# A change to a kernel

A Trainium2 kernel in raw Bass. Each change is traced through the code before it is run; then its result is given, and at the end why.

## The inputs

From the reference program:

~~~python
D_MODEL = 1024
BATCH = 1
SEQ = 256
DEPTH = 2
MEM_LEN = 256
HEAD_DIM = 64
EPS = 1e-6
A_WIDTH = D_MODEL // 2
A_HEADS = A_WIDTH // HEAD_DIM
MOBA_BLOCK = 256
MOBA_TOPK = 3
MOBA_QCHUNK = 64
B_HEADS = 4
B_VW = D_MODEL // 4
B_DV = B_VW // B_HEADS
B_DK = B_DV // 2
B_KW = B_HEADS * B_DK
GATE_RANK = 16
GATE_TEMP = 16.0
GLA_CHUNK = 64
M_WIDTH = D_MODEL // 4
M_HEADS = 4
M_DH = M_WIDTH // M_HEADS
IN_SPLITS = (A_WIDTH, A_WIDTH, A_WIDTH, A_WIDTH,
             B_KW, B_KW, B_VW, B_VW, GATE_RANK,
             M_WIDTH, M_WIDTH)
IN_PROJ = sum(IN_SPLITS)
DEPTH_2 = 1
HG_HEADS = 8
HG_KDIM = 128
HG_VDIM = 128
HG_CHUNK = 64
HG_WIDTH_K = HG_HEADS * HG_KDIM
HG_WIDTH_V = HG_HEADS * HG_VDIM
MLA_HEADS = 8
MLA_Q_RANK = 384
MLA_KV_RANK = 256
MLA_NOPE = 128
MLA_ROPE = 64
MLA_VDIM = 128
MLA_QK_DIM = MLA_NOPE + MLA_ROPE
ROPE_THETA = 10000.0
Q_BLOCK = 128
N_BRANCH = 2
IN_COLS = sum(IN_SPLITS_2)
N_GROUPS = 8
EXPERTS_PER_GROUP = 8
TOP_K_IN_GROUP = 2
EXPERT_FF = 512
def setup_inputs(seed=0):
    out = dict(first_inputs(seed))
    for name, value in second_inputs(seed + 1).items():
        if name != "x":
            out[name + "_2"] = value
    return out
def setup_inputs(seed=0):
    import zlib
    import numpy as np
    out = dict(_drawn_inputs(seed))
    spreads = {}
    factors = {'g_pre': 4.266,
     'g_q_moba': 3.509,
     'g_k_moba': 7.122,
     'g_gla_out': 5.162,
     'g_mem': 8.0,
     'g_q_mem': 8.0,
     'g_k_mem': 7.326,
     'attn_norm_w_2': 3.013,
     'hg_out_norm_w_2': 21.8,
     'mla_q_norm_w_2': 8.0,
     'mla_kv_norm_w_2': 8.0,
     'router_group_b_2': 32.232,
     'router_expert_b_2': 46.352,
     'final_norm_w_2': 8.084,
     'hg_lower_bound_2': 4.0,
     'ffn_norm_w_2': 8.0,
     'router_group_w_2': 4.666,
     'router_expert_w_2': 4.92,
     'expert_w1_2': 4.604,
     'expert_w3_2': 4.298,
     'expert_w2_2': 4.328}
    for name, (base, spread) in spreads.items():
        noise = np.random.default_rng([zlib.crc32(name.encode()), seed]).standard_normal(out[name].shape)
        drawn = base * np.exp(spread * noise) if base else spread * noise
        out[name] = __import__('jax').numpy.asarray(drawn.astype(out[name].dtype))
    for name, factor in factors.items():
        out[name] = (out[name] * factor).astype(out[name].dtype)
    return out
~~~

## The kernel

This version passes the check below. Parts that the changes do not touch are left out, as marked.

~~~python
from collections import deque
from contextlib import ExitStack, nullcontext
import concourse.bass as bass
from concourse import mybir
F32 = mybir.dt.float32
I32 = mybir.dt.int32
F32R = mybir.dt.float32r
ALU = mybir.AluOpType
ACTF = mybir.ActivationFunctionType
AXX = mybir.AxisListType.X
D = 1024
NE = 64
CAP = 32
EPS = 1e-6
# ... lines 15 to 30 left out
EXP_LN = "natural_log_exp_and_others"
SILU = "silu_and_others"
# ... lines 33 to 50 left out
class Book:
    def __init__(self):
        self.value, self.count, self.dry = {}, {}, True
    def mark(self, sem, *names):
        n = self.count[sem.name] = self.count.get(sem.name, 0) + 1
        self.newest = (sem, n)
        for k in names:
            if self.dry:
                assert k not in self.value, k
                self.value[k] = (sem, n)
            else:
                assert self.value[k] == (sem, n), k
        return sem
    def also(self, *name):
        if self.dry:
            assert name not in self.value, name
            self.value[name] = self.newest
    def at(self, *name):
        return (None, 0) if self.dry else self.value[name]
    def ever(self, *name):
        return (None, 0) if self.dry else self.value.get(name, (None, 0))
# ... lines 72 to 75 left out
        self.e, self.met = e, {}
    def wait_ge(self, sem, value):
        if sem is not None and self.met.get(sem.name, 0) < value:
            self.met[sem.name] = value
            self.e.wait_ge(sem, value)
class Nothing:
    def then_inc(self, sem, by):
        return self
# ... lines 84 to 88 left out
    def value_load(self, ap):
        return 0
    def If(self, what):
        return nullcontext()
# ... lines 93 to 142 left out
def order_of_work(uses):
    P = Plan()
    add, get, put = P.add, P.get, P.put
    P.pieces = []
    P.ends = {}
# ... lines 148 to 156 left out
    last = len(uses) - 2
# ... lines 158 to 194 left out
        P.ends[u] = ("whole", u)
# ... lines 196 to 217 left out
        B = get()
# ... lines 219 to 264 left out
    def heads(l, what, bs):
# ... lines 266 to 274 left out
        def turned(t):
# ... lines 276 to 434 left out
        B = get()
        add("spread", B)
        put(B)
    def group(half):
# ... lines 439 to 446 left out
        for t in range(2):
# ... lines 448 to 452 left out
            def turned(t=t):
# ... lines 454 to 474 left out
    def compressed(what, n):
# ... lines 476 to 487 left out
        def turned(t):
# ... lines 489 to 497 left out
    def up_projections():
# ... lines 499 to 501 left out
        for half in range(2):
# ... lines 503 to 511 left out
            for t in range(2):
# ... lines 513 to 516 left out
                def turned(t=t, nt=nt, half=half):
# ... lines 518 to 593 left out
        live, before = [], None
# ... lines 595 to 651 left out
    def ends():
# ... lines 653 to 667 left out
        def turned():
            if len(P.pool) < 2:
                return False
            A, B = get(), get()
# ... lines 672 to 682 left out
        A, B = get(), get()
# ... lines 684 to 693 left out
def program(nc, A, out, cap=CAP):
    with ExitStack() as ctx:
        def sem(n):
            return ctx.enter_context(nc.semaphore(n))
# ... lines 698 to 702 left out
        flagi = ctx.enter_context(nc.sbuf_tensor("flagi", [1, 1], I32))
        posi = ctx.enter_context(nc.sbuf_tensor("posi", [128, 2], I32))
        def mem(kb, cols):
            a = int(kb * 256)
            return arena[:, a:a + cols]
        banks = [ctx.enter_context(nc.psum_tensor(f"ps{i}", [128, 512], F32)) for i in range(8)]
        def ps(B):
            return banks[B[0]]
        slots = [mem(16 * i, 4096) for i in range(7)]
# ... lines 712 to 719 left out
        xk = oG
        done_ = oG
# ... lines 722 to 773 left out
        fw = cst[:, 128:1152]
# ... lines 775 to 777 left out
        CT = [mem(176 + i, 256) for i in range(2)]
        H1s, H3s = mem(178, 512), mem(180, 512)
        hid = [mem(182, 128), mem(182.5, 128)]
        sil = [mem(183, 128), mem(183.5, 128)]
        Ys = mem(184, 1024)
# ... lines 783 to 786 left out
        cov = mem(197.5, 128).rearrange("p (t e) -> p t e", t=2)
# ... lines 788 to 801 left out
        SS = {n: sm(2) for n in (0, "mem", 1, 2, "cq", "ckv")}
# ... lines 803 to 809 left out
        guess = {what: (sm(n), sm(n)) for what, n in (("row", 2), ("heads", 16), ("gla", 4), ("hg", 4), ("c", 2))}
        sm_at[0] = 0
        SS[3], SS["end"] = sm(2), sm(2)
        guess["late"] = sm(2), sm(2)
        gmx, ohg, es, emx, s8, before_g, before_e = sm(2), t2(8), t2(8), sm(2), t2(8), t2(8), t2(8)
        gx, gs, den, c8 = t2(8), sm(2), sm(2), t2(8)
        ends = sm(4)
# ... lines 817 to 822 left out
        s_cst, s_x, s_mem, s_pk = sem("s_cst"), sem("s_xl"), sem("s_ml"), sem("s_pk")
        s_first = [sem("s_first0"), sem("s_first1")]
        s_lb, s_wr, s_fw, s_out = sem("s_lb"), sem("s_wr"), sem("s_fw"), sem("s_out")
        s_gu = [sem("s_gu0"), sem("s_gu1")]
        s_w = [sem(f"s_w{i}") for i in range(7)]
        f_w = [sem(f"f_w{i}") for i in range(3)]
        s_last = [sem("s_last0"), sem("s_last1")]
        pe_mult, pe_turn, pe_full, pe_prob, pe_lin = (sem(n) for n in ("pe_mult", "pe_turn", "pe_full", "pe_prob", "pe_lin"))
        pe_moe, pe_x = sem("pe_moe"), sem("pe_x")
        act_hi, act_turned, act_out, act_norm, act_prob, act_lin = (
            sem(n) for n in ("act_hi", "act_turned", "act_out", "act_norm", "act_prob", "act_lin"))
        act_moe = sem("act_moe")
# ... lines 835 to 842 stand in the diff
        mark, at, ever = book.mark, book.at, book.ever
        NU = len(uses)
        def slot_of(u):
            s = 6 if u == NU - 1 else u % 2
            return slots[s][:, 0:uses[u][2] * uses[u][3]].rearrange("p (k n) -> p k n", k=uses[u][2])
        def landed(u, k=0):
# ... lines 849 to 855 left out
        def expert_slot(m):
            k = 8 if m % 3 < 2 else 4
            return slots[RING[m % 7]].rearrange("p (k n) -> p k n", k=k)
# ... lines 859 to 867 left out
        def turned(n, k2):
# ... lines 869 to 882 left out
        def in_runs(ap, n):
            return ap.rearrange("p (c k) -> p c k", k=n)
# ... lines 885 to 900 left out
        acc = [[banks[0], banks[1]], [banks[2], banks[3]]]
        B4, B5, B6, B7 = banks[4:8]
        FIRST = (0, 2, 4, 6, 1, 3, 5, 7)
        first_banks = banks[0], banks[1], banks[2], B7
        def tensor(e):
            w = Waits(e)
            def room(B):
                b, n = B
                w.wait_ge(*ever("outA", b, n - 1))
                w.wait_ge(*ever("outV", b, n - 1))
# ... lines 911 to 914 left out
            for kind, *s in plan.steps:
                if kind == "mult":
# ... lines 917 to 921 left out
                    for j, (t, c0, n, B, o) in enumerate(jobs):
                        if first and o == 0:
                            room(B)
                        last = j == len(jobs) - 1 or jobs[j + 1][3] != B
# ... lines 926 to 1106 left out
                elif kind == "qn":
                    u, half, h, B = s
                    W = slot_of(u)
# ... lines 1110 to 1119 left out
                elif kind == "qp":
                    u, half, t, nt, B = s
                    W = slot_of(u)
# ... lines 1123 to 1127 left out
                elif kind == "kn":
                    u, h, B = s
                    W = slot_of(u)
# ... lines 1131 to 1140 left out
                elif kind == "mla v":
                    u, t, half, B = s
                    W = slot_of(u)
# ... lines 1144 to 1200 left out
                elif kind == "turn x":
# ... lines 1202 to 1205 left out
                    for t in range(2):
                        w.wait_ge(*at("new x", 2, k0 // 4, t))
                        for k in range(4):
                            i = e.transpose(ps((A_, B)[k // 2])[:, k % 2 * 256 + t * 128:k % 2 * 256 + t * 128 + 128],
                                            xk[:, t, (k0 + k) * 128:(k0 + k) * 128 + 128], ident)
# ... lines 1211 to 1223 left out
                elif kind == "end":
                    book.also("end", s[0], "pe")
# ... lines 1226 to 1230 left out
            def scales(g):
                B = banks[3][:, 0:256] if g == 0 else B7[:, 256:512]
# ... lines 1233 to 1239 left out
            def gather(g, n, k):
                B = first_banks[n % 4][:, 0:256] if g == 0 else B7[:, 256:512]
                for half in range(2):
                    for t in range(2):
                        w.wait_ge(*at("glo", half, t))
                if g == 0:
                    w.wait_ge(*at("ranks out"))
                    if n >= 4:
# ... lines 1248 to 1254 stand in the diff
                        i = e.matmul(B, o[:, t, k * 128:k * 128 + 128], OH[:, t].rearrange("p e s -> p (e s)"),
                                     start=t == 0 and o is ghi, stop=t == 1 and o is glo)
                i.then_inc(mark(pe_x, ("in x", g, k)), 1)
            def up(ex, which):
                q = ex % 8 * 32
                B = (B4, B5)[which]
                m = 3 * ex + which
                Wn, Xs = expert_slot(m), XS[ex // 8 % 2]
                w.wait_ge(*expert_landed(m))
                if ex:
                    w.wait_ge(*at("ys", ex - 1, which))
                for i in range(2):
                    for j in range(4):
                        k = 2 * j + i
                        w.wait_ge(*at("x", ex // 8, k))
                        o = e.matmul(B[32 * j:32 * j + 32, :], Xs[:, k, q:q + 32], Wn[:, k, :], start=i == 0, stop=i == 1)
                o.then_inc(mark(pe_moe, ("up", ex, which), ("expert", m)), 1)
            def combine(ex, h):
                w.wait_ge(*at("ct", ex))
                w.wait_ge(*at("ys", ex, h))
                for t in range(2):
                    i = e.matmul(acc[t][h][:, :], CT[ex % 2][:, t * 128:t * 128 + 128], Ys[:, h * 512:h * 512 + 512],
# ... lines 1277 to 1284 stand in the diff
                w.wait_ge(*at("hid", ex))
                w.wait_ge(*((s_last[h], 16) if ex == NE - 1 else expert_landed(m)))
                w.wait_ge(*at("h", ex, h))
                for j in range(4):
                    i = e.matmul(B[32 * j:32 * j + 32, :], hid[ex % 2][:, 32 * j:32 * j + 32], W2[:, j, h * 512:h * 512 + 512],
                                 start=True, stop=True)
# ... lines 1291 to 1321 stand in the diff
                    w.wait_ge(*at("hid", 0))
# ... lines 1323 to 1347 stand in the diff
                        if n:
                            w.wait_ge(fv_hid, n)
                        W = slots[i].rearrange("p (k n) -> p k n", k=8)
                        for k in range(8):
                            o = e.matmul(B[:, :], hT[:, k, t * 128:t * 128 + 128], W[:, k, :], start=k == 0, stop=k == 7)
                    o.then_inc(fp_up, 1)
                    w.wait_ge(fv_hid, n + 1)
                    if n:
                        w.wait_ge(fv_turned, n)
                    for j in range(4):
# ... lines 1358 to 1384 stand in the diff
            def use(want):
                if want != table[0]:
                    table[0] = want
                    e.preload_act_table_set(want)
            def run(o, i, f, scale=1.0, **more):
                if f in TABLES:
                    use(TABLES[f])
                return e.activation(o, i, f, scale=scale, **more)
            def copy(o, i, scale=1.0):
                return e.activation(o, i, ACTF.Copy, scale=scale)
            def phase(n):
                for q in ("pe", "act", "dve"):
                    w.wait_ge(*at("end", n, q))
            def root(what, width, *key):
                ms, r0 = (o[:, 0:width] for o in guess[what])
                use(EXP_LN)
                w.wait_ge(*at("ms", *key))
                run(r0, ms, ACTF.Ln).then_inc(mark(act_norm), 1)
                w.wait_ge(*book.newest)
                run(r0, r0, ACTF.Exp, scale=-0.5).then_inc(mark(act_norm, ("r0", *key)), 1)
            def squared(B, sq, heads, dim, *key):
                w.wait_ge(*ever("F", sq[0], sq[1], sq[2] - 1))
                w.wait_ge(*ever("FA", sq[0], sq[1], sq[2] - 1))
# ... lines 1408 to 1411 left out
                run(o, i, ACTF.Square).then_inc(mark(act_norm, ("squared", *key)), 1)
            for kind, *s in plan.steps:
                if kind == "stats sum":
                    n, = s
                    if n in (0, "mem"):
                        w.wait_ge(*((s_x, 16) if n == 0 else (s_mem, 16)))
                        run(oG[:, 0, :], (x if n == 0 else memx)[:, 0, :], ACTF.Square, accum_out=SS[n][:, 0:1]).then_inc(
# ... lines 1419 to 1421 left out
                elif kind == "turn":
# ... lines 1423 to 1425 left out
                    _, gain, hi, lo = turned(n, k2)
# ... lines 1427 to 1433 left out
                    if gain is None:
                        o = copy(hi, i)
                    else:
                        copy(hi[:, 0, :], i[:, 0, :], scale=gain[:, 0:1])
                        o = copy(hi[:, 1, :], i[:, 1, :], scale=gain[:, 1:2])
# ... lines 1439 to 1459 left out
                elif kind == "decay log":
# ... lines 1461 to 1465 left out
                    w.wait_ge(*ever("F", *sq[1][0:2], sq[1][2] - 1))
                    run(az, z, ACTF.Abs).then_inc(mark(act_norm), 1)
# ... lines 1468 to 1485 left out
                            copy(mv_[l][:, t, :], ps(bs[t])[:, 256:512], scale=SS["mem"][:, t:t + 1]).then_inc(
                                mark(act_out, ("V", "mem", l, t)), 1)
# ... lines 1488 to 1514 left out
                elif kind == "turn k":
# ... lines 1516 to 1521 left out
                    copy(dst[:, :, t * 128:t * 128 + 128], ps(B)[:, 0:n * 128].rearrange("p (j s) -> p j s", j=n),
                         scale=g8[what, l] if (what, l) in g8 else p(gain)).then_inc(mark(act_turned, ("qkT", what, l, t), ("outA", *B)), 1)
# ... lines 1524 to 1537 left out
                    src = ps(B) if a[0] == "mem" else place(a, i, "S")[0]
# ... lines 1539 to 1548 left out
                elif kind in ("gla exp", "hg exp"):
                    if kind == "gla exp":
                        l, t, DX, B, E = s
                        scale = 1.0 / 16.0
                    else:
                        g, t, h4, B, E = s
                        scale = 1.0
# ... lines 1556 to 1614 left out
                elif kind == "residual":
                    l, half, bs = s
                    cs = slice(half * 512, half * 512 + 512)
                    for t in range(2):
                        w.wait_ge(*at("new x", l, half, t))
                        run(ntb[t] if l == 2 else oG[:, t, cs], (xk if l == 2 else x)[:, t, cs], ACTF.Square,
                            accum_out=squares[:, 2 * half + t:2 * half + t + 1]).then_inc(
# ... lines 1622 to 1648 left out
                elif kind == "spread":
                    B, = s
                    w.wait_ge(*at("in", *B))
                    copy(spread, ps(B)[:, 0:256]).then_inc(mark(act_out, ("spread",), ("outA", *B)), 1)
# ... lines 1653 to 1658 left out
                elif kind == "i out":
                    half, bs = s
                    w.wait_ge(*at("r2", 2))
                    for t in range(2):
                        w.wait_ge(*at("in", *bs[t]))
                        copy(v[:, t, half * 512:half * 512 + 512], ps(bs[t])[:, :], scale=R2[2][:, t:t + 1]).then_inc(
# ... lines 1665 to 1673 left out
                elif kind == "c sq":
                    what, bs, sq = s
                    n = 384 if what == "cq" else 256
                    for t in range(2):
                        w.wait_ge(*at("in", *bs[t]))
                        w.wait_ge(*ever("F", *sq[t][0:2], sq[t][2] - 1))
                        w.wait_ge(*ever("FA", *sq[t][0:2], sq[t][2] - 1))
                        run(sqb[sq[t][1]][:, 0:n], ps(bs[t])[:, 0:n], ACTF.Square, accum_out=SS[what][:, t:t + 1]).then_inc(
# ... lines 1682 to 1684 left out
                elif kind == "turn ckv":
# ... lines 1686 to 1688 left out
                    copy(kpT[:, t * 128:t * 128 + 128], ps(B)[:, 256:384]).then_inc(
                        mark(act_turned, ("kp", t), ("outA", *B)), 1)
                elif kind == "qn":
# ... lines 1692 to 1695 left out
                    copy(qnT[:, half * 4 + h:half * 4 + h + 2, :].rearrange("p h s -> p (h s)"), ps(B)[:, :],
                         scale=192.0 ** -0.5).then_inc(mark(act_out, ("qn", half * 4 + h), ("outA", *B)), 1)
                elif kind == "turn qp":
                    half, t, nt, B = s
                    w.wait_ge(*at("in", *B))
                    copy(qpT[:, half * 2:half * 2 + 2, t * 128:t * 128 + 128],
                         ps(B)[:, 0:256].rearrange("p (j s) -> p j s", j=2), scale=192.0 ** -0.5).then_inc(
                        mark(act_turned, ("qp", half, t), ("outA", *B)), 1)
                elif kind == "kn":
                    u, h, B = s
                    w.wait_ge(*at("in", *B))
                    copy(knT[:, h:h + 2, :].rearrange("p h s -> p (h s)"), ps(B)[:, :]).then_inc(
                        mark(act_out, ("kn", h), ("outA", *B)), 1)
                elif kind == "mla v":
                    u, t, half, B = s
                    w.wait_ge(*at("in", *B))
                    copy(V[:, t, half * 512:half * 512 + 512], ps(B)[:, :]).then_inc(
                        mark(act_out, ("V", "mla", t, half), ("outA", *B)), 1)
                elif kind == "hg gate":
                    half, bs, sq = s
                    use(SILU)
                    for t in range(2):
                        w.wait_ge(*ever("F", *sq[t][0:2], sq[t][2] - 1))
                        w.wait_ge(*at("in", *bs[t]))
                        run(sqb[sq[t][1]], ps(bs[t])[:, :], ACTF.Silu, scale=SS[2][:, t:t + 1]).then_inc(
                            mark(act_out, ("hg silu", half, t), ("outA", *bs[t])), 1)
                elif kind == "gate out":
                    name, half, bs = s
                    use(SIGMOID)
                    phase("mixers")
                    for t in range(2):
                        w.wait_ge(*at("in", *bs[t]))
                        run((sa if name == "sa" else sb_)[:, t, half * 512:half * 512 + 512], ps(bs[t])[:, :],
                            ACTF.Sigmoid, scale=SS[2][:, t:t + 1]).then_inc(mark(act_out, (name, t, half), ("outA", *bs[t])), 1)
                elif kind == "table":
                    use(EXP_LN)
                elif kind == "end":
                    book.also("end", s[0], "act")
            w.wait_ge(*at("gx"))
# ... lines 1735 to 1777 stand in the diff
                    accum_out=ends[:, 2 * h + t:2 * h + t + 1]).then_inc(mark(act_norm, ("end squares", t, h)), 1)
            root("late", 2, "row", "end")
# ... lines 1780 to 1785 stand in the diff
                return e.tensor_copy(o, i)
            def tt(o, a, b, op):
                return e.tensor_tensor(o, a, b, op)
            def ts(o, a, s1, s2, op0, op1=None):
                if s2 is None:
                    return e.tensor_scalar(o, a, s1, None, op0)
                return e.tensor_scalar(o, a, s1, s2, op0, op1)
            def stt(o, a, s1, b, op0, op1):
                return e.scalar_tensor_tensor(out=o, in0=a, scalar=s1, in1=b, op0=op0, op1=op1)
            def total(o, i, op, negate=False):
                return e.tensor_reduce(o, i, AXX, op, negate=negate)
            def phase(n):
                for q in ("pe", "act", "dve"):
                    w.wait_ge(*at("end", n, q))
            def mean(what, ss, n, *key, eps=None):
                width = ss.shape[1]
                ms = guess[what][0][:, 0:width]
                if eps is None:
                    o = ts(ms, ss, 1.0 / n, EPS, ALU.mult, ALU.add)
                else:
                    each = width // eps.shape[1]
                    for t in range(eps.shape[1]):
                        part = slice(t * each, t * each + each)
                        o = ts(ms[:, part], ss[:, part], 1.0 / n, eps[:, t:t + 1], ALU.mult, ALU.add)
                o.then_inc(mark(dve_norm, ("ms", *key)), 1)
            def rsqrt(what, ss, *key):
                ms, r0 = (o[:, 0:ss.shape[1]] for o in guess[what])
                w.wait_ge(*at("r0", *key))
                tt(ss, r0, r0, ALU.mult).then_inc(mark(dve_norm), 1)
                w.wait_ge(*book.newest)
                tt(ss, ss, ms, ALU.mult).then_inc(mark(dve_norm), 1)
                w.wait_ge(*book.newest)
                ts(ss, ss, -0.5, 1.5, ALU.mult, ALU.add).then_inc(mark(dve_norm), 1)
                w.wait_ge(*book.newest)
                tt(ss, ss, r0, ALU.mult).then_inc(mark(dve_norm, ("rstd", *key)), 1)
                w.wait_ge(*book.newest)
            def summed(ss, sq, heads, dim, *key):
                w.wait_ge(*at("squared", *key))
                total(ss, sqb[sq[1]][:, 0:heads * dim].rearrange("p (h d) -> p h d", h=heads), ALU.add).then_inc(
# ... lines 1825 to 1828 left out
            def rotate(src, dst, nh, t, *names, factor=None):
# ... lines 1830 to 1833 left out
                def times(o, a, b):
                    if factor is None:
                        return tt(o, a, b, ALU.mult)
                    return stt(o, a, factor, b, ALU.mult, ALU.mult)
# ... lines 1838 to 1849 left out
            def low(half, t):
# ... lines 1851 to 1854 left out
                tt(glo[:, t, cs], xk[:, t, cs], ghi[:, t, cs].bitcast(F32), ALU.subtract).then_inc(
                    mark(dve_route, ("glo", half, t)), 1)
            for kind, *s in plan.steps:
# ... lines 1858 to 1862 left out
                elif kind == "stats sum":
                    n, = s
                    ss = SS[n]
                    if n in (1, 2):
                        for half in range(2):
                            w.wait_ge(*at("squares", n - 1, half, 1))
                        tt(ss, squares[:, 0:2], squares[:, 2:4], ALU.add).then_inc(mark(dve_norm), 1)
# ... lines 1870 to 1940 left out
                elif kind == "heads sum":
                    l, what, sq = s
                    n, rows = HEADWISE[what][0], "mem" if what == "mk" else l
                    ss = SS[what]
# ... lines 1945 to 1948 left out
                elif kind == "heads norm":
                    l, what, bs, nt = s
                    n, width = HEADWISE[what]
                    ss = SS[what]
# ... lines 1953 to 2060 left out
                elif kind == "gla norm":
                    l, t, O = s
                    ss, o = SS["gla"][t], oG[:, t, 512:768]
# ... lines 2064 to 2074 left out
                elif kind == "hg norm":
                    g, t, O = s
                    ss = SS["hg"][t]
# ... lines 2078 to 2195 left out
                elif kind == "c norm":
                    what, bs, nt = s
                    n, ss = 384 if what == "cq" else 256, SS[what]
# ... lines 2199 to 2273 left out
            ts(ohg, before_g, 0.5, None, ALU.is_lt).then_inc(mark(dve_route), 1)
# ... lines 2275 to 2289 left out
            stt(rk, banks[6][:, 0:128].rearrange("p (t e) -> p t e", t=2), 1.0, Sel, ALU.add, ALU.mult).then_inc(
                mark(dve_route, ("ranks out",)), 1)
            w.wait_ge(*book.newest)
            def onehots(g):
                w.wait_ge(*ever("in x", g - 1, 7))
                for t in range(2):
                    tt(OH[:, t], bc(rk[:, t, 8 * g:8 * g + 8], 2, CAP), bc(c("places"), 1, 8), ALU.is_equal).then_inc(
                        mark(dve_moe, ("oh", "g", g, t)), 1)
            def scales(g):
                B = banks[3][:, 0:256] if g == 0 else B7[:, 256:512]
                w.wait_ge(*at("in r", g))
                copy(R, B).then_inc(mark(dve_moe, ("r", g)), 1)
            def weighted(g):
                for t in range(2):
                    w.wait_ge(*at("oh", "g", g, t))
                w.wait_ge(*at("cw"))
                w.wait_ge(*ever("in ct", 8 * g - 1))
                for t in range(2):
                    for j in range(4):
                        o = tt(OC[:, t, :, j, :], OH[:, t].bitcast(F32), bc(Cw[:, t, 8 * g:8 * g + 8], 2, CAP), ALU.mult)
                o.then_inc(mark(dve_moe, ("oc", g)), 1)
            def gathered(g, n, k):
                B = first_banks[n % 4][:, 0:256] if g == 0 else B7[:, 256:512]
                w.wait_ge(*at("r", g))
                w.wait_ge(*at("in x", g, k))
                if g >= 2:
                    w.wait_ge(*at("up", 8 * g - 9, 1))
                stt(XS[g % 2][:, k, :], B, p("gffn")[:, k:k + 1], R, ALU.mult, ALU.mult).then_inc(mark(dve_moe, ("x", g, k)), 1)
            onehots(0)
            scales(0)
            for n, k in enumerate(FIRST):
                gathered(0, n, k)
            ts(s8, before_e, 1.5, None, ALU.is_lt).then_inc(mark(dve_route), 1)
# ... lines 2323 to 2348 left out
            tt(Cw.rearrange("p t (g e) -> p t g e", g=8), bc(ohg, 3, 8), bc(c8, 2, 8), ALU.mult).then_inc(
                mark(dve_route, ("cw",)), 1)
            ts(cov, rk, float(cap), None, ALU.is_gt).then_inc(mark(dve_route), 1)
            w.wait_ge(*book.newest)
            tt(cov, cov, Cw, ALU.mult).then_inc(mark(dve_route), 1)
            w.wait_ge(*book.newest)
            for t in range(2):
# ... lines 2356 to 2377 stand in the diff
                    total(fl[0:1, 0:1], B6[0:1, 0:128], ALU.max).then_inc(mark(dve_moe, ("worst out",)), 1)
                    w.wait_ge(*book.newest)
# ... lines 2380 to 2428 stand in the diff
            w.wait_ge(s_fw, 16)
# ... lines 2430 to 2437 stand in the diff
            e.tensor_tensor_reduce(dump[3], x[:, 1, 512:1024], x[:, 1, 512:1024], 1.0, 0.0, ALU.mult, ALU.add,
                                   ends[:, 3:4]).then_inc(mark(dve_norm, ("end squares", 1, 1)), 1)
            for t, h in ((0, 0), (1, 0), (0, 1), (1, 1)):
                w.wait_ge(*at("end squares", t, h))
            tt(SS["end"], ends[:, 0:2], ends[:, 2:4], ALU.add).then_inc(mark(dve_norm), 1)
            w.wait_ge(*book.newest)
            mean("late", SS["end"], D, "row", "end")
            weigh(1)
            rsqrt("late", SS["end"], "row", "end")
# ... lines 2447 to 2452 stand in the diff
                for q in ("pe", "act", "dve"):
                    w.wait_ge(*at("end", n, q))
            def weights(u):
                if u == 0:
                    for h in range(2):
                        e.dma_start(slot_of(u)[:, 4 * h:4 * h + 4, :], uses[u][1][:, 4 * h:4 * h + 4, :]).then_inc(s_first[h], 16)
                    return
# ... lines 2460 to 2464 left out
            def expert(m):
                ex, which = divmod(m, 3)
                src = A[("expert_w1_2", "expert_w3_2", "expert_w2_2")[which]][0, ex]
# ... lines 2468 to 2476 left out
                if m == 3 * NE - 1:
# ... lines 2478 to 2482 left out
            e.dma_start(x, A["x"].rearrange("a (t p) d -> p (a t) d", p=128)).then_inc(s_x, 16)
            e.dma_start(cst[:, 0:128], A["cst"][:, 0:128]).then_inc(s_pk, 16)
            e.dma_start(pk, A["pk"]).then_inc(s_pk, 16)
            weights(0)
            e.dma_start(cst[:, 128:NCS], A["cst"][:, 128:NCS]).then_inc(s_cst, 16)
            e.dma_start(posi[:, :], A["pos"]).then_inc(s_cst, 16)
            weights(1)
            e.dma_start(memx, A["mem"].rearrange("a (t p) d -> p (a t) d", p=128)).then_inc(s_mem, 16)
            for l in range(2):
                e.dma_start(wgu[0:16, l * 128:l * 128 + 128], A["w_gate_up"][l]).then_inc(s_gu[l], 16)
            for u in (*range(2, NU - 2), NU - 1, NU - 2):
                if u == 22:
                    w.wait_ge(*at("fin", ("moba", 1), 7))
                    e.dma_start(lb, A["hg_lower_bound_2"].partition_broadcast(128)).then_inc(s_lb, 16)
                weights(u)
            e.dma_start(Wr[:, :, 0:8], A["router_group_w_2"][0].rearrange("(p k) e -> p k e", k=8)).then_inc(s_wr, 16)
            e.dma_start(Wr[:, :, 8:72], A["router_expert_w_2"][0].rearrange("(p k) e -> p k e", k=8)).then_inc(s_wr, 16)
# ... lines 2500 to 2523 stand in the diff
        book.again()
        block = ctx.enter_context(nc.Block())
        block.tensor(tensor)
        block.scalar(scalar)
        block.vector(vector)
        block.sync(sync)
def constants():
# ... lines 2531 to 2560 left out
    put("eps", EPS)
# ... lines 2562 to 2607 left out
~~~

## The check

Each version is built for the chip and then run in the instruction-level simulator with its race detector on. The run must end, and the outputs must be finite and agree with the reference within bounds. A version can fail by a data race, a semaphore race, a deadlock, NaN or inf, wrong values, a read of memory that it has not written, or a refusal by the build. The simulator fills memory that was never written with NaN and refuses most reads of bytes that still belong to an earlier tile.

## Change 1, to the kernel above

~~~diff
--- before.py
+++ after.py
@@ -835,8 +835,9 @@
         dve_lo, dve_turned, dve_out, dve_norm, dve_prob, dve_lin = (
             sem(n) for n in ("dve_lo", "dve_turned", "dve_out", "dve_norm", "dve_prob", "dve_lin"))
         dve_route, dve_moe = sem("dve_route"), sem("dve_moe")
-        fp_up, fp_turn, fp_down, fa_silu, fv_hid, fv_turned, fv_sum = (
-            sem(n) for n in ("fp_up", "fp_turn", "fp_down", "fa_silu", "fv_hid", "fv_turned", "fv_sum"))
+        fp_up, fp_turn, fp_down, fa_silu, fa_norm, fv_hid, fv_turned, fv_sum, fv_norm, fv_out, f_out = (
+            sem(n) for n in ("fp_up", "fp_turn", "fp_down", "fa_silu", "fa_norm", "fv_hid", "fv_turned", "fv_sum", "fv_norm",
+                             "fv_out", "f_out"))
         uses = streams(A)
         plan = order_of_work(uses)
         book = Book()
@@ -1248,7 +1249,7 @@
                         w.wait_ge(*at("x", 0, FIRST[n - 4]))
                 else:
                     w.wait_ge(*(at("x", g, k - 1) if k else at("r", g)))
-                    w.wait_ge(*ever("ct", 8 * (g - 1) + k))
+                    w.wait_ge(*ever("ct", 8 * (g - 1) + k - 1))
                 for t in range(2):
                     w.wait_ge(*at("oh", "g", g, t))
                     for o in (ghi, glo):
@@ -1277,8 +1278,8 @@
                                  start=ex == 0, stop=ex == NE - 1)
                     if ex == NE - 1:
                         i.then_inc(mark(pe_moe, ("sum", t, h)), 1)
-                    elif t and h:
-                        i.then_inc(mark(pe_moe, ("combined", ex)), 1)
+                    elif t:
+                        i.then_inc(mark(pe_moe, ("combined", ex, h)), 1)
             def down(ex, h):
                 B, m = (B4, B5)[h], 3 * ex + 2
                 W2 = expert_slot(m)
@@ -1291,31 +1292,32 @@
                 i.then_inc(mark(pe_moe, ("y", ex, h), *([("expert", m)] if h else [])), 1)
             def turn_h(ex, h):
                 w.wait_ge(*at("h", ex, h))
-                if ex:
+                if h:
+                    w.wait_ge(*at("sil", ex))
+                elif ex:
                     w.wait_ge(*at("hid", ex - 1))
                 for j in range(4):
                     i = e.matmul(B6[:, 128 * h + 32 * j:128 * h + 32 * j + 32], (H1s, H3s)[h][:, j * 128:j * 128 + 128], c("S4"),
                                  start=True, stop=True)
-                return i
+                i.then_inc(mark(pe_moe, ("h turned", ex, h)), 1)
             def turn_c(ex):
                 g = ex // 8
                 w.wait_ge(*at("oc", g))
                 if ex:
                     w.wait_ge(*at("ct", ex - 1))
-                if g and ex % 8 == 0:
-                    w.wait_ge(*at("x", g, 7))
+                if g < 7:
+                    w.wait_ge(*at("x", g + 1, ex % 8))
                 for t in range(2):
                     i = e.transpose(B7[:, t * 128:t * 128 + 128], OC[:, t, ex % 8].rearrange("p j s -> p (j s)"), ident)
                 i.then_inc(mark(pe_moe, ("in ct", ex)), 1)
             scales(0)
             for n, k in enumerate(FIRST):
                 gather(0, n, k)
-            for ex in range(NE - 1):
+            for ex in range(NE):
                 g = ex // 8
                 up(ex, 0)
                 if ex:
                     combine(ex - 1, 0)
-                    combine(ex - 1, 1)
                 up(ex, 1)
                 if ex == 1:
                     w.wait_ge(*at("mxr"))
@@ -1323,25 +1325,29 @@
                     e.transpose(B6[0:1, 0:128], mxr, ident).then_inc(mark(pe_moe, ("worst",)), 1)
                     w.wait_ge(*at("worst out"))
                 turn_h(ex, 0)
-                turn_h(ex, 1).then_inc(mark(pe_moe, ("h turned", ex)), 1)
-                turn_c(ex)
+                if ex:
+                    combine(ex - 1, 1)
+                turn_h(ex, 1)
                 if g < 7:
                     if ex % 8 == 0:
                         scales(g + 1)
                     gather(g + 1, 0, ex % 8)
+                else:
+                    turn_c(ex)
                 down(ex, 0)
                 down(ex, 1)
-            combine(NE - 2, 0)
-            combine(NE - 2, 1)
-            book.also("end", "moe", "pe")
+                if g < 7:
+                    turn_c(ex)
+            combine(NE - 1, 0)
+            combine(NE - 1, 1)
             w.wait_ge(*at("flag"))
             over = e.value_load(flagi[0:1, 0:1])
             with e.If(over > 0):
-                w.wait_ge(*at("end", "moe", "act"))
-                w.wait_ge(*at("end", "moe", "dve"))
+                w.wait_ge(*at("out", 1, 0))
+                w.wait_ge(*at("out", 1, 1))
                 for n in range(2 * NE):
                     ex, t = divmod(n, 2)
-                    for i, B in ((2, B4), (3, B5)):
+                    for i, B in ((0, B4), (1, B5)):
                         w.wait_ge(f_w[0], 16 * (ex + 1))
                         w.wait_ge(f_w[1], 16 * (ex + 1))
                         w.wait_ge(f_w[2], 16 * (ex + 1))
@@ -1358,27 +1364,15 @@
                         o = e.transpose(B6[:, j * 128:j * 128 + 128], H3s.rearrange("p (f j) -> p j f", j=4)[:, j, :], ident)
                     o.then_inc(fp_turn, 1)
                     w.wait_ge(fv_turned, n + 1)
-                    W = slots[5].rearrange("p (k n) -> p k n", k=4)
+                    if n:
+                        w.wait_ge(fv_sum, 2 * n)
+                    W = slots[2].rearrange("p (k n) -> p k n", k=4)
                     for h in range(2):
-                        if n or h:
-                            w.wait_ge(fv_sum, 2 * n + h)
                         for j in range(4):
-                            o = e.matmul(B7[:, :], Ys[:, j * 128:j * 128 + 128], W[:, j, h * 512:h * 512 + 512], start=j == 0,
-                                         stop=j == 3)
-                        o.then_inc(fp_down, 1)
-                w.wait_ge(fv_sum, 4 * NE)
+                            o = e.matmul(acc[0][h][:, :], Ys[:, j * 128:j * 128 + 128], W[:, j, h * 512:h * 512 + 512],
+                                         start=j == 0, stop=j == 3)
+                    o.then_inc(fp_down, 1)
             e.end_ifs()
-            w.met.clear()
-            up(NE - 1, 0)
-            turn_h(NE - 1, 0).then_inc(mark(pe_moe, ("h turned", NE - 1)), 1)
-            turn_c(NE - 1)
-            up(NE - 1, 1)
-            w.wait_ge(*at("sil", NE - 1))
-            turn_h(NE - 1, 1).then_inc(mark(pe_moe, ("last turned",)), 1)
-            down(NE - 1, 0)
-            down(NE - 1, 1)
-            combine(NE - 1, 0)
-            combine(NE - 1, 1)
         def scalar(e):
             w = Waits(e)
             table = [None]
@@ -1735,43 +1729,20 @@
             run(gx, gx, ACTF.Exp).then_inc(mark(act_moe, ("gx exp",)), 1)
             w.wait_ge(*at("es"))
             run(es, es, ACTF.Exp).then_inc(mark(act_moe, ("es exp",)), 1)
-            def silu(ex):
-                w.wait_ge(*at("h turned", ex))
+            for ex in range(NE):
+                w.wait_ge(*at("up", ex, 0))
+                w.wait_ge(*ever("h turned", ex - 1, 0))
+                copy(H1s.rearrange("p (j f) -> p j f", j=4), B4[:, :].rearrange("p (f j) -> p j f", j=4)).then_inc(
+                    mark(act_moe, ("h", ex, 0)), 1)
+                w.wait_ge(*at("h turned", ex, 0))
                 w.wait_ge(*ever("hid", ex - 2))
                 run(sil[ex % 2], B6[:, 0:128], ACTF.Silu).then_inc(mark(act_moe, ("sil", ex)), 1)
-            def first_h(ex):
-                w.wait_ge(*at("up", ex, 0))
-                w.wait_ge(*ever("h turned", ex - 1))
-                copy(H1s.rearrange("p (j f) -> p j f", j=4), B4[:, :].rearrange("p (f j) -> p j f", j=4)).then_inc(
-                    mark(act_moe, ("h", ex, 0)), 1)
-            def down(ex, h):
-                w.wait_ge(*at("y", ex, h))
-                w.wait_ge(*ever("combined", ex - 1))
-                copy(Ys[:, 512 * h:512 * h + 512], (B4, B5)[h][:, :]).then_inc(mark(act_moe, ("ys", ex, h)), 1)
-            for ex in range(NE - 1):
-                first_h(ex)
-                silu(ex)
-                down(ex, 0)
-            book.also("end", "moe", "act")
-            w.wait_ge(*at("flag"))
-            over = e.value_load(flagi[0:1, 0:1])
-            with e.If(over > 0):
-                w.wait_ge(*at("end", "moe", "pe"))
-                w.wait_ge(*at("end", "moe", "dve"))
-                for n in range(2 * NE):
-                    w.wait_ge(fp_up, n + 1)
-                    if n:
-                        w.wait_ge(fp_turn, n)
-                        w.wait_ge(fv_hid, n)
-                    e.activation(H1s, B4[:, :], ACTF.Silu, scale=SS[3][:, n % 2:n % 2 + 1]).then_inc(fa_silu, 1)
-                w.wait_ge(fv_sum, 4 * NE)
-            e.end_ifs()
-            w.met.clear()
-            first_h(NE - 1)
-            silu(NE - 1)
-            use(EXP_LN)
-            down(NE - 1, 0)
-            down(NE - 1, 1)
+                if ex == NE - 1:
+                    use(EXP_LN)
+                for h in range(1 + (ex == NE - 1)):
+                    w.wait_ge(*at("y", ex, h))
+                    w.wait_ge(*ever("combined", ex - 1, h))
+                    copy(Ys[:, 512 * h:512 * h + 512], (B4, B5)[h][:, :]).then_inc(mark(act_moe, ("ys", ex, h)), 1)
             for t, h in ((0, 0), (1, 0), (0, 1)):
                 w.wait_ge(*at("y out", t, h))
                 run(dump[t + 2 * h], x[:, t, 512 * h:512 * h + 512], ACTF.Square,
@@ -1780,6 +1751,27 @@
             w.wait_ge(*at("rstd", "row", "end"))
             for t in range(2):
                 copy(done_[:, t, 0:512], weighed[:, t, :], scale=SS["end"][:, t:t + 1]).then_inc(mark(act_out, ("out", t, 0)), 1)
+            w.wait_ge(*at("flag"))
+            over = e.value_load(flagi[0:1, 0:1])
+            with e.If(over > 0):
+                w.wait_ge(*at("out", 1, 1))
+                e.preload_act_table_set(SILU)
+                for n in range(2 * NE):
+                    w.wait_ge(fp_up, n + 1)
+                    if n:
+                        w.wait_ge(fp_turn, n)
+                        w.wait_ge(fv_hid, n)
+                    e.activation(H1s, B4[:, :], ACTF.Silu, scale=SS[3][:, n % 2:n % 2 + 1]).then_inc(fa_silu, 1)
+                e.preload_act_table_set(EXP_LN)
+                w.wait_ge(fv_sum, 4 * NE)
+                for t in range(2):
+                    e.activation(mem(188 + 4 * t, 1024), x[:, t, :], ACTF.Square, accum_out=SS["end"][:, t:t + 1]).then_inc(fa_norm, 1)
+                ms, r0 = guess["late"]
+                w.wait_ge(fv_norm, 1)
+                e.activation(r0, ms, ACTF.Ln).then_inc(fa_norm, 1)
+                w.wait_ge(fa_norm, 3)
+                e.activation(r0, r0, ACTF.Exp, scale=-0.5).then_inc(fa_norm, 1)
+            e.end_ifs()
         def vector(e):
             w = Waits(e)
             def copy(o, i):
@@ -2356,22 +2348,12 @@
                 o = ts(cov[:, t, :], cov[:, t, :], SS[3][:, t:t + 1], None, ALU.mult)
             o.then_inc(mark(dve_route), 1)
             weighted(0)
-            def second_h(m):
+            for m in range(NE):
+                g = m // 8
                 w.wait_ge(*at("up", m, 1))
-                w.wait_ge(*ever("h turned", m - 1))
+                w.wait_ge(*ever("h turned", m - 1, 1))
                 copy(H3s.rearrange("p (j f) -> p j f", j=4), B5[:, :].rearrange("p (f j) -> p j f", j=4)).then_inc(
                     mark(dve_moe, ("h", m, 1)), 1)
-            def hidden(m):
-                w.wait_ge(*at("sil", m))
-                w.wait_ge(*ever("y", m - 2, 1))
-                tt(hid[m % 2], sil[m % 2], B6[:, 128:256], ALU.mult).then_inc(mark(dve_moe, ("hid", m)), 1)
-            def turned_c(m):
-                w.wait_ge(*at("in ct", m))
-                w.wait_ge(*ever("combined", m - 2))
-                copy(CT[m % 2], B7[:, 0:256]).then_inc(mark(dve_moe, ("ct", m)), 1)
-            for m in range(NE - 1):
-                g = m // 8
-                second_h(m)
                 if m == 1:
                     total(mxr, rk.rearrange("p t e -> p (t e)"), ALU.max).then_inc(mark(dve_moe, ("mxr",)), 1)
                     w.wait_ge(*at("worst"))
@@ -2380,49 +2362,27 @@
                     ts(fl[0:1, 1:2], fl[0:1, 0:1], float(cap), None, ALU.is_gt).then_inc(mark(dve_moe), 1)
                     w.wait_ge(*book.newest)
                     copy(flagi[:, :], fl[0:1, 1:2]).then_inc(mark(dve_moe, ("flag",)), 1)
-                hidden(m)
-                turned_c(m)
+                w.wait_ge(*at("h turned", m, 1))
+                w.wait_ge(*at("sil", m))
+                w.wait_ge(*ever("y", m - 2, 1))
+                tt(hid[m % 2], sil[m % 2], B6[:, 128:256], ALU.mult).then_inc(mark(dve_moe, ("hid", m)), 1)
                 if g < 7:
                     if m % 8 == 0:
                         onehots(g + 1)
                         scales(g + 1)
                     gathered(g + 1, 0, m % 8)
-                    if m % 8 == 7:
-                        weighted(g + 1)
-                w.wait_ge(*at("y", m, 1))
-                w.wait_ge(*ever("combined", m - 1))
-                copy(Ys[:, 512:1024], B5[:, :]).then_inc(mark(dve_moe, ("ys", m, 1)), 1)
-            book.also("end", "moe", "dve")
-            def natural(t, h):
-                return xk[:, t, :].rearrange("p (k c) -> p c k", k=8)[:, 64 * h:64 * h + 64, :]
-            w.wait_ge(*at("flag"))
-            over = e.value_load(flagi[0:1, 0:1])
-            with e.If(over > 0):
-                w.wait_ge(*at("end", "moe", "pe"))
-                w.wait_ge(*at("end", "moe", "act"))
-                for n in range(2 * NE):
-                    m, t = divmod(n, 2)
-                    w.wait_ge(fp_up, n + 1)
-                    w.wait_ge(fa_silu, n + 1)
-                    if n:
-                        w.wait_ge(fp_turn, n)
-                    stt(H3s, B5[:, :], cov[:, t, m:m + 1], H1s, ALU.mult, ALU.mult).then_inc(fv_hid, 1)
-                    w.wait_ge(fp_turn, n + 1)
-                    if n:
-                        w.wait_ge(fp_down, 2 * n)
-                    copy(Ys[:, 0:512], B6[:, :]).then_inc(fv_turned, 1)
-                    for h in range(2):
-                        w.wait_ge(fp_down, 2 * n + h + 1)
-                        if n or h:
-                            w.wait_ge(fv_sum, 2 * n + h)
-                        tt(natural(t, h), natural(t, h), in_runs(B7[:, :], 8), ALU.add).then_inc(fv_sum, 1)
-                w.wait_ge(fv_sum, 4 * NE)
-            e.end_ifs()
-            w.met.clear()
-            turned_c(NE - 1)
-            second_h(NE - 1)
-            w.wait_ge(*at("last turned"))
-            hidden(NE - 1)
+                    w.wait_ge(*at("y", m, 1))
+                    w.wait_ge(*ever("combined", m - 1, 1))
+                    copy(Ys[:, 512:1024], B5[:, :]).then_inc(mark(dve_moe, ("ys", m, 1)), 1)
+                w.wait_ge(*at("in ct", m))
+                w.wait_ge(*ever("combined", m - 2, 1))
+                copy(CT[m % 2], B7[:, 0:256]).then_inc(mark(dve_moe, ("ct", m)), 1)
+                if g < 7 and m % 8 == 7:
+                    weighted(g + 1)
+                if g == 7 and m < NE - 1:
+                    w.wait_ge(*at("y", m, 1))
+                    w.wait_ge(*ever("combined", m - 1, 1))
+                    copy(Ys[:, 512:1024], B5[:, :]).then_inc(mark(dve_moe, ("ys", m, 1)), 1)
             def weigh(t):
                 w.wait_ge(*at("y out", t, 0))
                 tt(weighed[:, t, :], x[:, t, 0:512], fw[:, 0:512], ALU.mult).then_inc(mark(dve_norm), 1)
@@ -2430,8 +2390,9 @@
             for h in range(2):
                 for t in range(2):
                     w.wait_ge(*at("sum", t, h))
-                    tt(in_runs(x[:, t, h * 512:h * 512 + 512], 8), natural(t, h), in_runs(acc[t][h][:, :], 8), ALU.add).then_inc(
-                        mark(dve_moe, ("y out", t, h)), 1)
+                    tt(in_runs(x[:, t, h * 512:h * 512 + 512], 8),
+                       xk[:, t, :].rearrange("p (k c) -> p c k", k=8)[:, 64 * h:64 * h + 64, :],
+                       in_runs(acc[t][h][:, :], 8), ALU.add).then_inc(mark(dve_moe, ("y out", t, h)), 1)
                 if h == 0:
                     weigh(0)
             w.wait_ge(*at("y out", 1, 1))
@@ -2447,6 +2408,44 @@
             for t in range(2):
                 stt(done_[:, t, 512:1024], x[:, t, 512:1024], SS["end"][:, t:t + 1], fw[:, 512:1024], ALU.mult, ALU.mult).then_inc(
                     mark(dve_norm, ("out", t, 1)), 1)
+            w.wait_ge(*at("flag"))
+            over = e.value_load(flagi[0:1, 0:1])
+            with e.If(over > 0):
+                w.wait_ge(*at("out", 1, 0))
+                for n in range(2 * NE):
+                    m, t = divmod(n, 2)
+                    w.wait_ge(fp_up, n + 1)
+                    w.wait_ge(fa_silu, n + 1)
+                    if n:
+                        w.wait_ge(fp_turn, n)
+                    stt(H3s, B5[:, :], cov[:, t, m:m + 1], H1s, ALU.mult, ALU.mult).then_inc(fv_hid, 1)
+                    w.wait_ge(fp_turn, n + 1)
+                    if n:
+                        w.wait_ge(fp_down, n)
+                    copy(Ys[:, 0:512], B6[:, :]).then_inc(fv_turned, 1)
+                    w.wait_ge(fp_down, n + 1)
+                    if n:
+                        w.wait_ge(fv_sum, 2 * n)
+                    for h in range(2):
+                        o = x[:, t, h * 512:h * 512 + 512]
+                        tt(o, o, acc[0][h][:, :], ALU.add).then_inc(fv_sum, 1)
+                ms, r0 = guess["late"]
+                ss = SS["end"]
+                w.wait_ge(fa_norm, 2)
+                ts(ms, ss, 1.0 / D, EPS, ALU.mult, ALU.add).then_inc(fv_norm, 1)
+                w.wait_ge(fa_norm, 4)
+                tt(ss, r0, r0, ALU.mult).then_inc(fv_norm, 1)
+                w.wait_ge(fv_norm, 2)
+                tt(ss, ss, ms, ALU.mult).then_inc(fv_norm, 1)
+                w.wait_ge(fv_norm, 3)
+                ts(ss, ss, -0.5, 1.5, ALU.mult, ALU.add).then_inc(fv_norm, 1)
+                w.wait_ge(fv_norm, 4)
+                tt(ss, ss, r0, ALU.mult).then_inc(fv_norm, 1)
+                w.wait_ge(fv_norm, 5)
+                w.wait_ge(s_out, 64)
+                for t in range(2):
+                    stt(done_[:, t, :], x[:, t, :], ss[:, t:t + 1], fw, ALU.mult, ALU.mult).then_inc(fv_out, 1)
+            e.end_ifs()
         def sync(e):
             w = Waits(e)
             def phase(n):
@@ -2500,24 +2499,27 @@
             e.dma_start(fw, A["final_norm_w_2"].partition_broadcast(128)).then_inc(s_fw, 16)
             for m in range(3 * NE):
                 expert(m)
-            w.wait_ge(*at("flag"))
-            over = e.value_load(flagi[0:1, 0:1])
-            with e.If(over > 0):
-                for q in ("pe", "act", "dve"):
-                    w.wait_ge(*at("end", "moe", q))
-                for ex in range(NE):
-                    if ex:
-                        w.wait_ge(fp_down, 4 * ex)
-                    for i, (name, k) in enumerate((("expert_w1_2", 8), ("expert_w3_2", 8), ("expert_w2_2", 4))):
-                        e.dma_start(slots[(2, 3, 5)[i]].rearrange("p (k n) -> p k n", k=k),
-                                    A[name][0, ex].rearrange("(p k) n -> p k n", k=k)).then_inc(f_w[i], 16)
-            e.end_ifs()
-            w.met.clear()
             for t in range(2):
                 for h in range(2):
                     cs = slice(h * 512, h * 512 + 512)
                     w.wait_ge(*at("out", t, h))
                     e.dma_start(out[0, t * 128:t * 128 + 128, cs], done_[:, t, cs]).then_inc(s_out, 16)
+            w.wait_ge(*at("flag"))
+            over = e.value_load(flagi[0:1, 0:1])
+            with e.If(over > 0):
+                w.wait_ge(s_out, 64)
+                for ex in range(NE):
+                    if ex:
+                        w.wait_ge(fp_down, 2 * ex)
+                    for i, (name, k) in enumerate((("expert_w1_2", 8), ("expert_w3_2", 8), ("expert_w2_2", 4))):
+                        e.dma_start(slots[i].rearrange("p (k n) -> p k n", k=k),
+                                    A[name][0, ex].rearrange("(p k) n -> p k n", k=k)).then_inc(f_w[i], 16)
+                for t in range(2):
+                    w.wait_ge(fv_out, t + 1)
+                    e.dma_start(out[0, t * 128:t * 128 + 128, :], done_[:, t, :]).then_inc(f_out, 16)
+                w.wait_ge(f_out, 32)
+            e.end_ifs()
+            w.met.clear()
             w.wait_ge(s_out, 64)
         for engine in (tensor, scalar, vector, sync):
             engine(Nothing())
~~~

### Trace

1. Hunks in order.
 - Semaphores: adds `fa_norm`, `fv_norm`, `fv_out`, `f_out`.
 - `gather`: for g>=1 the wait `ct 8(g-1)+k` becomes `ct 8(g-1)+k-1` (bank B7, columns 256:512).
 - `combine`: marks `("combined", ex, h)` per half.
 - `turn_h`: for h=1 waits `sil ex`; marks `("h turned", ex, h)` (B6).
 - `turn_c`: waits `x g+1, ex%8` when g<7 (B7, columns 0:256).
 - PE loop: now runs NE experts, reordered; the overflow `If` moves to the end and uses slots 0, 1, 2 and banks 0, 1.
 - ACT loop: `h`, `sil` and `ys` half 0; tail `If` with table preloads and a fresh norm.
 - DVE loop: reordered; tail `If` adds into x and recomputes the norm.
 - SP: normal stores first, then the `If`, ending with `f_out`.

2. PE stream for ex=0: up0, up1, turn_h0, turn_h1, scales(1), gather(1,0,0), down0, down1, turn_c(0).
 ACT: waits up(0,0), writes H1s, marks h(0,0); waits `h turned 0,0`; Silu, marks sil(0); then y(0,0), copies Ys half 0.
 DVE: up(0,1), H3s, h(0,1); waits `h turned 0,1`, which PE issues after sil(0); hid(0); onehots(1); scales(1); gathered(1,0,0); y(0,1), ys; `in ct 0`; ct(0).
 PE gather(1,0,0) waits r(1), oh(1) and `ever("ct", -1)`, which is (None,0). All producers precede. PE down waits hid(0) and h(0,h). turn_c(0) waits oc(0) and x(1,0), both earlier on DVE. No cycle.

3. Does ex=1 close? PE: up(1,0) waits ys(0,0), from ACT, after y(0,0). combine(0,0) waits ct(0) and ys(0,0); ct(0) is DVE's last act of trip 0 and needs turn_c(0), already issued. up(1,1) waits ys(0,1). Then mxr: DVE issues h(1,1) first, then `total(mxr…)`, then waits `worst`; PE waits mxr, a left-out line 1322, transposes into B6, waits `worst out`. The diff's printed context shows `w.wait_ge(*at("hid", 0))` before the transpose, so B6 is free there. Then turn_h(1,0) waits h(1,0) and hid(0); combine(0,1); turn_h(1,1) waits sil(1).
 ACT's copy to H1s in trip 1 waits `h turned 0,0`. This closes.

4. B6: turn_h(ex,0) writes columns 0:128 while ACT or DVE may read? hid(ex-1) is awaited, and DVE's hid follows sil(ex-1). turn_h(ex,1) writes columns 128:256 after sil(ex), so ACT's Silu read and PE's write in the same bank are ordered. DVE's reader waits `h turned ex,1`. Both matmuls use start=True; disjoint columns and no accumulation across them, so cleared bits are harmless.

5. B7: PE gather writes columns 256:512; DVE reads columns 0:256 in ct copy. For gather(g+1,0,k) at ex=8g+k the wait is ct(ex-1), the latest ct copy. Next writer turn_c(ex) waits x(g+1,k), DVE's read of the gathered half. Next gather (ex+1) waits ct(ex) through `k`: index 8(g)+k+1-1. At k=0: first scales(g+1) writes B7 columns 256:512, before gather; its waits are left out (lines 1233-1239). Its predecessor in B7 is ct(8g-1); does PE already hold that? combine(ex-1,0), issued earlier in trip ex, waits ct(ex-1). So yes. Gather k=0 then waits r(g). For g=7: turn_c(ex) before down waits ct(ex-1); x is not needed because gathered(7,0,7) at ex=55 was awaited by turn_c(55). Closed.

6. OC: weighted(g+1) waits `in ct 8(g+1)-1` and is after ct(8g+7). turn_c(8g+8) waits oc(g+1). OH for g+1 is set by onehots at m%8==0; `weighted` reads OH of g+1 at m%8==7, while onehots(g+2) comes later on the same engine, and waits in x(g+1,7). Does a later onehots write overtake weighted's read? In trip m=8g+8 DVE waits `h turned m,1` before onehots, and PE issues that after waiting h(m,1), a DVE copy later than `weighted`, so the read precedes. But with g=7: DVE trip 56 reads oc(7) only. Fine.
 XS: gathered(g+1) for g+1>=2 waits `up 8g-1,1`: the code's `8*g-9` with its own g, i.e. for target group G waits up(8G-9): last expert of G-2. G=2 gives 7. XS[0] last read by expert 7. Right.

7. CT: slot m%2 rewritten after `combined m-2, 1`. combined(ex,1) is marked after the t loop at t=1; both halves precede on PE. PE issues combine(m-2,1) in trip m-1. Good. Ys half h rewritten by trip m after `combined m-1,h`: combine(m-1,0) and (m-1,1) are in trip m before down. Good.
 Is B4 safe? up(ex,0) after ys(ex-1,0); down(ex,0) waits h(ex,0). B5 likewise with h(ex,1). `hid[ex%2]` waits y(ex-2,1). sil[ex%2] waits hid(ex-2). H1s waits h turned(ex-1,0), and H3s (ex-1,1).

8. Group 7 DVE order: h, hid, `in ct`, ct, then ys for m<63. PE: turn_c(m) before down. Both ys(63,*) come from ACT: loop range 2 at the last trip; `combined 62,h` exists since combine(62,*) runs at ex=63. combined marks stop at 62. combine(63) waits ys(63,0), ys(63,1) from ACT. Good. ACT's `use(EXP_LN)` follows the last Silu.

9. Does `expert_landed` / slot reuse on SP change? SP `expert(m)` waits on lines left out (2468-2476), presumably reading ("expert", m) marks; marks persist for each up and for down h=1. Order on PE per expert is still m=3ex, 3ex+1, 3ex+2. The mark order in pe_moe is counted by Book: single engine, so monotonic.
 The old text marked ("up",63,…) after the If; that merely moves. `at("end","moe",…)` uses are removed with their three `also` lines; other uses in unseen lines cannot be judged.

10. Semaphore counts across engines: act_moe and dve_moe are each incremented by one engine. `ys` half 0 by act_moe; half 1 by dve_moe, except 63 by act_moe. Book.dry asserts unique keys: ("h turned", ex, h), ("combined", ex, h) unique. `ever("h turned",-1,0)` gives (None,0). `at("x", g+1, …)` exists for g<7. Good.
 The flag: DVE marks flag in trip 1; each engine waits it at the end. PE's `at("flag")` follows combine(63).

11. Is the overflow branch taken? Under these inputs `cap=32` of 256 tokens with top-2 experts; factors enlarge the router, so unknown. If taken: SP waits s_out 64, loads slots 0..2. Slot 0 at 16 KiB·0 to slot 2 at 16 KiB·2: RING use is over, because out marks follow all sums. PE waits out(1,0) and out(1,1) before banks B4, B5. DVE waits out(1,0); its own H3s and Ys accesses follow fp_up. B6 and Ys are idle. Banks 0 and 1: both t use acc[0][h], and the fv_sum wait 2n precedes reuse. fp_down now counts n per trip: DVE waits n+1; SP waits 2·ex. All consistent: 128 trips, one increment each. PE reaches fp_down with both halves complete since matmuls finish in order.

12. Layout of the added product in the branch. The normal sum reads `acc` through `in_runs(…,8)` into a matching `in_runs` x view, adding the xk view with k outer. So normal acc columns are natural, as W2's columns are `h*512:…`. The branch adds natural acc to natural x. x now holds the full y. Correct. Does the branch need x unscaled? `weighed` and `done_` are separate; dump receives Squares. So x survives; xk = oG = done_ is overwritten, but x is the base now. hT feeds W: its construction is not altered.

13. Norm in the branch: Square for x both t after fv_sum 4·NE=256 (128 trips × 2); accum to SS["end"]; fa_norm reaches 2, DVE ms, fv_norm 1, Ln 3, Exp 4. DVE chain waits 2..5. Scratch `mem(188…, 1024)` and `mem(192…)`: 188 to 196 KiB, below `cov` at 197.5; the names there are placed in lines not printed. DVE's rewrite of SS["end"] follows ACT copies? ACT in program order. done_ rewritten after s_out 64. SP waits fv_out, stores, waits f_out 32. A second store to `out` follows s_out 64, so ordered.

14. s_out wait by DVE with 4 increments of 16: total 64, full count, sound. DVE's wait precedes nothing else on s_out. The sync tail waits s_out 64 after met.clear.

15. Remaining: ACT table state across `If`: preloads inside restore EXP_LN. ACT's Square in the tail precedes; fine. PE `w.met` after the `If` has no later waits, so dropping clear is harmless. Riskiest new access is gather into B7 against ct's read; `ever("ct", 8 * (g - 1) + k - 1)` with turn_c's `x` wait closes it. In DVE trip m with g<7, `in ct m` comes after y(m,1), as PE issues it. The forecast is a pass, residual doubt on unseen lines and the branch's scratch.

Verdict before the run: it passes the check (chance of passing: 85 in 100).

### Result

The version passed the check. It also gave the right result on a Trainium2 chip.

## Why change 1 passed

A near version failed with a semaphore race:

~~~text
SemaphoreRace: The program ends on core 0 but no engine of the core is ordered after these semaphore increments. Wait for each on core 0 before the program ends (a plain Pool drain also waits for Pool's own DMAs):
  semaphore $109 s_out: SP (I-18328) (incremented it to 16), SP (I-18330) (incremented it to 32), SP (I-18332) (incremented it to 48), SP (I-18334) (incremented it to 64)
~~~

From that version to this one:

~~~diff
--- before.py
+++ after.py
@@ -2520,4 +2520,5 @@
                 w.wait_ge(f_out, 32)
             e.end_ifs()
+            w.met.clear()
             w.wait_ge(s_out, 64)
         for engine in (tensor, scalar, vector, sync):
~~~

The place that broke in the near version is the end of `sync`. After the change the four result stores each do `.then_inc(s_out, 16)`, and the first `w.wait_ge(s_out, 64)` stands inside `with e.If(over > 0):`. `Waits.wait_ge` emits a wait only if `self.met.get(sem.name, 0) < value`, and it sets `met` while the program is being built, whether or not the branch will run. So after the conditional wait `met` already holds 64 for `s_out`.

Without a reset, the last `w.wait_ge(s_out, 64)` would emit nothing. On the path that skips the branch, no engine would then be ordered after the stores. DVE's own `s_out` wait is conditional too.

`w.met.clear()` after the branch makes the last wait real. The near version differs by that line alone. Its message names the four SP increments to 16, 32, 48 and 64 with nothing ordered after them; that the dropped final wait is the reason is read from `Waits`.

The rule that each of the four store increments must be waited for before the program ends comes from the message; the caching comes from the code. The other three engines issue no wait through `w` after their new `If`, so they need no reset.

The trace in hindsight. The forecast was right. Step 14 reached the deciding line ("The sync tail waits s_out 64 after met.clear") but never said that the conditional wait fills the cache; step 15 weighed the missing clear only for PE and ranked the B7 gather as riskiest.

False: step 3, "PE waits mxr, a left-out line 1322"; `w.wait_ge(*at("mxr"))` is printed in the diff, and line 1322 is `w.wait_ge(*at("hid", 0))`, which is printed in the kernel listing and not, as that step says, in the diff's context. Step 6, "DVE trip 56 reads oc(7) only"; DVE writes it through `weighted(7)` in trip 55, and PE's `turn_c(56)` waits for it. Step 12, "hT feeds W"; `hT` and `W` are the two operands of one `e.matmul`, and SP loads `W`'s slot from the expert weights.

Steps 5, 9, 11 and 13 rested partly on left-out lines: the waits in `scales`, the expert loads, buffer placement. The pass settles the path that ran.

To carry over. When a wait helper that remembers past waits is used inside a runtime branch, check that its memory is cleared after the branch before any later wait on the same semaphore and value, above all the one that closes the output stores.
